# A change to a kernel

A Trainium2 kernel in raw Bass. Each change is traced through the code before it is run; then its result is given, and at the end why.

## The inputs

From the reference program:

~~~python
D_MODEL = 1024
BATCH = 1
SEQ = 256
DEPTH = 2
CHUNK = 64
EPS = 1e-6
POOL_WINDOWS = (2, 4, 8, 16)
POOL_GROUP = D_MODEL // 4
POOL_WIDTH = 4 * POOL_GROUP
SGU_LEN = 128
SGU_HEAD_DIM = 128
SGU_WIDTH = D_MODEL
SGU_HEADS = SGU_WIDTH // SGU_HEAD_DIM
GLA_HEADS = 4
GLA_KW = D_MODEL // 2
GLA_VW = D_MODEL
GLA_DK = GLA_KW // GLA_HEADS
GLA_DV = GLA_VW // GLA_HEADS
GLA_RANK = 16
GLA_TAU = 16.0
SB_HEAD_DIM = 128
SB_WIDTH = D_MODEL
SB_HEADS = SB_WIDTH // SB_HEAD_DIM
SB_QBLOCK = 128
EVEN_SIZES = (POOL_WIDTH, SGU_WIDTH, SGU_WIDTH, POOL_WIDTH + SGU_WIDTH)
ODD_SIZES = (GLA_KW, GLA_KW, GLA_VW, GLA_RANK, SB_WIDTH, SB_WIDTH, SB_WIDTH, GLA_VW + SB_WIDTH)
EVEN_IN = sum(EVEN_SIZES)
ODD_IN = sum(ODD_SIZES)
EVEN_MIX = POOL_WIDTH + SGU_WIDTH
ODD_MIX = GLA_VW + SB_WIDTH
N_EVEN = (DEPTH + 1) // 2
N_ODD = DEPTH // 2
DEPTH_2 = 1
MIX_WIDTH = D_MODEL
D_CONV = MIX_WIDTH // 2
D_SSM = MIX_WIDTH - D_CONV
CONV_HEAD_DIM = 64
CONV_HEADS = D_CONV // CONV_HEAD_DIM
def setup_inputs(seed=0):
    out = dict(first_inputs(seed))
    for name, value in second_inputs(seed + 1).items():
        if name != "x":
            out[name + "_2"] = value
    return out
def setup_inputs(seed=0):
    import zlib
    import numpy as np
    out = dict(_drawn_inputs(seed))
    spreads = {}
    factors = {'pool_scale': 4.191,
     'sgu_norm_g': 8.0,
     'sgu_b': 3.499,
     'gla_gate_b': 8.0,
     'gla_norm_g': 8.0,
     'ffn1_norm_2': 7.069,
     'lambda_re_2': 64.0,
     'lambda_im_2': 22.832,
     'log_dt_2': 26.8,
     'ssm_b_re_2': 32.608,
     'ssm_b_im_2': 33.008,
     'ssm_c_re_2': 34.808,
     'ssm_c_im_2': 32.248,
     'glu_b_2': 28.426,
     'out_norm_conv_2': 27.477,
     'out_norm_ssm_2': 24.925,
     'ffn2_norm_2': 8.0}
    for name, (base, spread) in spreads.items():
        noise = np.random.default_rng([zlib.crc32(name.encode()), seed]).standard_normal(out[name].shape)
        drawn = base * np.exp(spread * noise) if base else spread * noise
        out[name] = __import__('jax').numpy.asarray(drawn.astype(out[name].dtype))
    for name, factor in factors.items():
        out[name] = (out[name] * factor).astype(out[name].dtype)
    return out
~~~

## The kernel

This version passes the check below. Parts that the changes do not touch are left out, as marked.

~~~python
from contextlib import ExitStack
import numpy as np
import concourse.bass as bass
from concourse import mybir
F32 = mybir.dt.float32
F32R = mybir.dt.float32r
U32 = mybir.dt.uint32
I32 = mybir.dt.int32
ALU = mybir.AluOpType
ACT = mybir.ActivationFunctionType
MUL, ADD, SUB, MAX, MIN = ALU.mult, ALU.add, ALU.subtract, ALU.max, ALU.min
P = 128
T = 256
D = 1024
EPS = 1e-6
# ... lines 16 to 22 left out
AHEAD_H, AHEAD_L = 3, 2
WORDS = 20496
# ... lines 25 to 30 left out
C_ALL = 934
def constants():
# ... lines 33 to 39 left out
    ic = np.stack([1.0 / np.minimum(t + 1, w) for w in (2, 2, 4, 4, 8, 8, 16, 16)])
    c[:, C_IC:C_IC + 128] = ic.reshape(1, 128)
    c[:, C_T:C_T + T] = np.arange(T)
    c[:, C_I32:C_I32 + 32] = np.eye(P)[:, :32] + np.eye(P)[:, 32:64] + np.eye(P)[:, 64:96] + np.eye(P)[:, 96:]
    c[:, C_K] = 1.0
    c[:, C_K + 1] = np.pi / 2
    c[:, C_K + 2] = 0.0
# ... lines 47 to 53 stand in the diff
    def wait_ge(self, sem, value):
        if value > self.seen.get(sem.name, 0):
            self.seen[sem.name] = value
            self.e.wait_ge(sem, value)
    def step(self, ins):
        ins.then_inc(self.steps, 1)
        self.n += 1
# ... lines 61 to 76 left out
def idle(n):
    for _ in range(n):
        yield
def unit_list(I):
# ... lines 81 to 109 left out
    ew, ow, wi = I["even_in_w"][0], I["odd_in_w"][0], I["w_in_2"][0]
    a0, a1, a2 = I["ada_w"][0], I["ada_w"][1], I["w_mod_2"][0]
# ... lines 112 to 128 left out
    for j in EORD:
        if j == 0:
            units.append(("pool", I["pool_w"][0].rearrange("g (k p) n -> p (g k) n", p=P), 8, 256))
        cols(f"eg{j}", ew, 3072 + 256 * j)
    for i, j in enumerate(EORD):
        rows(f"eo{i}", I["even_out_w"][0], 256 * j)
# ... lines 135 to 147 left out
    for j in range(8):
        rows(f"oo{j}", I["odd_out_w"][0], 256 * j)
    weave(ada(a1, 2, 3) + ada(a2, 0, 4), at, 3)
    at = len(units)
    ffn("f1", I["ffn1_w_gate_2"][0], I["ffn1_w_up_2"][0], I["ffn1_w_down_2"][0])
# ... lines 153 to 156 left out
    cols("glu", I["glu_w_2"][0], 0, 512, 4)
    for j in range(4):
        rows(f"wo{j}", I["w_out_2"][0], 256 * j)
    at = len(units)
    ffn("f2", I["ffn2_w_gate_2"][0], I["ffn2_w_up_2"][0], I["ffn2_w_down_2"][0])
    weave(ada(a2, 8, 9), at)
    return units
def ada_places(units, tails):
# ... lines 165 to 182 left out
    for nm, *_ in units:
# ... lines 184 to 200 left out
def build(nc, I, out):
    ctx = ExitStack()
    with ctx:
        def sb(name, shape, dt=F32):
            return ctx.enter_context(nc.sbuf_tensor(name, shape, dt))
        def sem(name):
            return ctx.enter_context(nc.semaphore(name))
# ... lines 208 to 219 left out
        RS = sb("RS", [P, 64])
        RR = sb("RR", [P, 16])
        cst = sb("cst", [P, C_ALL])
        VC = sb("VC", [P, 300])
        MOD = sb("MOD", [P, 24 + 24 + 72])
        PC = sb("PC", [P, 64])
        ACC = sb("ACC", [P, 1024])
        AR = sb("AR", [P, WORDS])
        pacc = ctx.enter_context(nc.psum_tensor("pacc", [P, 8, T], F32))
        pw = [ctx.enter_context(nc.psum_tensor(f"pw{i}", [P, 512], F32)) for i in range(4)]
        def ar(off, n):
            return AR[:, off:off + n]
# ... lines 232 to 235 left out
        ident = cst[:, C_ID:C_ID + P]
        ones = cst[:, C_ONE:C_ONE + P]
        negU = cst[:, C_NU:C_NU + P]
        negones = cst[:, C_NONE:C_NONE + P]
        ic = v3(cst[:, C_IC:C_IC + P], 8)
        tvec = cst[:, C_T:C_T + T]
        one_c = cst[:, C_K:C_K + 1]
        hpi_c = cst[:, C_K + 1:C_K + 2]
        packs = [[("c", I["c"], 8), ("cond", I["cond_2"], 8)],
                 [("norm_g", I["norm_g"], 16), ("ada_b", I["ada_b"], 48),
                  ("pool_scale", I["pool_scale"], 8), ("sgu_norm_g", I["sgu_norm_g"], 8),
                  ("final_g", I["final_g"], 8), ("gla_gate_b", I["gla_gate_b"], 4),
                  ("gla_norm_g", I["gla_norm_g"], 8)],
                 [("b_mod", I["b_mod_2"], 72), ("ffn1_norm", I["ffn1_norm_2"], 8), ("mix_norm", I["mix_norm_2"], 8),
                  ("conv_w", I["conv_w_2"], 12), ("ssm_d", I["ssm_d_2"], 4), ("glu_b", I["glu_b_2"], 4),
                  ("out_norm_conv", I["out_norm_conv_2"], 4), ("out_norm_ssm", I["out_norm_ssm_2"], 4),
                  ("ffn2_norm", I["ffn2_norm_2"], 8)],
                 [("final_norm", I["final_norm_2"], 8), ("lam_re", I["lambda_re_2"], 16),
                  ("lam_im", I["lambda_im_2"], 16)]]
        VR = v3(AR[:, 0:4 * P], 4)
# ... lines 256 to 262 left out
        def col(name, i=0, n=1):
            return VC[:, rows[name] + i:rows[name] + i + n]
# ... lines 265 to 273 left out
        units = unit_list(I)
# ... lines 275 to 279 left out
        def ada_done(m):
            n = sum(x <= m for x in ADA_PE)
            return (s_adp, n) if m in ADA_PE else (s_ada, m + 1 - n)
# ... lines 283 to 286 left out
            src = units[g // 2][1]
            return len(src) if type(src) is list else 1
        def landed(g):
            return s_ring[g % RING], 16 * sum(loads(x) for x in range(g % RING, g + 1, RING))
        def first_bank(c, q):
            return f2(pacc[:, 4 * q + 2 * c:4 * q + 2 * c + 2, :])
        def first_acc(c, q):
# ... lines 294 to 299 stand in the diff
        d_sguw, d_sgub, d_glr, d_glw = sem("d_sguw"), sem("d_sgub"), sem("d_glr"), sem("d_glw")
        d_ssm = [sem(f"d_ssm{i}") for i in range(4)]
        s_dr = sem("s_dr")
        s_hi = sem("s_hi")
        s_lo = sem("s_lo")
        s_use = sem("s_use")
        s_ada = sem("s_ada")
# ... lines 307 to 312 left out
        s_xr = sem("s_xr")
        s_gs = sem("s_gs")
        s_x2 = sem("s_x2")
        s_fill = sem("s_fill")
        s_bank = [sem(f"s_bank{i}") for i in range(4)]
        s_sil = sem("s_sil")
        s_lam = sem("s_lam")
        s_rr = sem("s_rr")
# ... lines 321 to 370 left out
        XN = AR[:, 512:512 + 2048].rearrange("p (a n) -> p a n", a=2)
        XR = AR[:, 8192:8192 + 2048].rearrange("p (a n) -> p a n", a=2)
        E_SWR, E_SWT, E_BB = 17792, 16768, 18816
        GLW = [AR[32 * q:32 * q + 16, 19840:20096] for q in range(2)]
        swT, swR, bB = v3(ar(E_SWT, 1024), 8), v3(ar(E_SWR, 1024), 8), ar(E_BB, 1024)
        DTR = AR[0:16, 2560:2688]
        M0, M1, M2 = MOD[:, 0:24], MOD[:, 24:48], MOD[:, 48:120]
        SIL, sil_e = PC[:, 16:32], PC[:, 32:48]
        DTC, GS, EBL, HG, NGB = PC[:, 0:16], PC[:, 48:56], PC[:, 32:48], PC[:, 32:40], PC[:, 40:44]
        FG2 = RS[:, 16:32].rearrange("p (k e) -> p k e", e=2)
        fg = col("final_g", 0, 8)
# ... lines 382 to 391 left out
        GLT = [AR[32 * q:32 * q + 16, 4096:4352] for q in range(2)]
# ... lines 393 to 414 left out
        LC = v3(ar(20160, 16 * 12), 12)
# ... lines 416 to 424 left out
        LA_, TH, _, SN, CN, LT1, LT2, LT3, CFR, CFI, LX1, LX2 = (LC[:, i, :] for i in range(12))
# ... lines 426 to 439 left out
        L_EVEN, L_ODD, L_F1, L_MIX, L_F2 = range(5)
# ... lines 441 to 454 left out
        full, gone, place = {}, {"ada0": (s_mod, 3), "ada1": (s_mod, 4)}, {}
        block = ctx.enter_context(nc.Block())
        @block.tensor
        def _(eng):
            p = Eng(eng, s_pe)
            side = Side()
            bank_n, fill_n, order = [0] * 4, [0], [0, 1, 2, 3]
            bank_free = [()] * 4
            cur = [0]
            def open_(name, until=None, hold=False):
                b = order.pop(0)
                if not hold:
                    order.append(b)
                for mark in bank_free[b]:
                    p.wait_ge(*mark)
                if until is None:
                    bank_n[b] += 1
                    until = (s_bank[b], bank_n[b])
                bank_free[b] = until if isinstance(until, list) else [until]
                gone[name] = bank_free[b][0]
                place[name] = b
                return pw[b]
            def back(name):
                order.append(place[name])
            def close(ins, *names):
                ins.then_inc(s_fill, 1)
                fill_n[0] += 1
                for name in names:
                    full[name] = (s_fill, fill_n[0])
            def mm(o, a, b, start=True, stop=True):
                return eng.matmul(o, a, b, start=start, stop=stop, skip_group_check=True)
# ... lines 486 to 489 left out
            def warm(n, name):
                pb = open_(name, (s_fill, fill_n[0] + 1))
                for _ in range(n):
                    last = mm(pb[:, 0:P], ident, ones)
                close(last, name)
# ... lines 495 to 518 left out
            def mm3s(L, k, outs, stationary, start, stop):
                p.wait_ge(s_hh, 8 * L + k + 1)
                for i, (o, a) in enumerate(zip(outs, stationary)):
                    mm(o, a[0], hh[:, k, :], start[i], False)
                    mm(o, a[1], hh[:, k, :], False, False)
                p.wait_ge(s_hl, 8 * L + k + 1)
                for o, a in zip(outs, stationary):
                    last = mm(o, a[0], hl[:, k, :], False, stop)
                return last
            def cols_T(L, name, until=None):
                k, a = unit(name)
                pb = open_(name, until)
# ... lines 531 to 538 left out
            def wide(L, name, bks, r0):
                k, a = unit(name)
                for half in range(2):
                    H, Lo = piece(2 * k + half, a)
                    for kk in range(2):
                        hk = r0 + 2 * half + kk
                        p.wait_ge(s_hh, 8 * L + hk + 1)
                        for m, pb in enumerate(bks):
                            mm(pb[:, :], hh[:, hk, m * P:m * P + P], H[:, kk, :], hk == 0, False)
                            mm(pb[:, :], hh[:, hk, m * P:m * P + P], Lo[:, kk, :], False, False)
                        p.wait_ge(s_hl, 8 * L + hk + 1)
                        for m, pb in enumerate(bks):
                            last = mm(pb[:, :], hl[:, hk, m * P:m * P + P], H[:, kk, :], False, hk == 7)
                    last.then_inc(s_use, 1)
            def cols_N(L, tag):
                for c in range(2):
                    names = [f"{tag}{2 * c + m}" for m in range(2)]
                    bks = [open_(nm) for nm in names]
                    wide(L, names[0], bks, 0)
                    wide(L, names[1], bks, 4)
# ... lines 559 to 561 left out
            def stats(pb, w, i, at, first, stop):
                p.wait_ge(s_sq, at + 1)
                for m in range(2):
                    for r in (slice(0, 64), slice(64, P)):
                        last = mm(pb[r, P * m:P * m + 64], SQT[:, i, P * m + r.start:P * m + r.stop], w,
# ... lines 567 to 569 left out
            def spread(name, c, z, until=None, hold=False):
                pb = open_(name, until, hold)
                p.wait_ge(s_r, z)
                for m in range(2):
                    last = mm(pb[:, m * P:m * P + P], RS[:, c + m:c + m + 1].to_broadcast([P, P]), ident)
                close(last, name)
# ... lines 576 to 603 left out
            def finish(L, weights=None):
                st = {}
                def sums(q):
                    for k in (2 * q, 2 * q + 1):
                        w = ones[:, 0:64] if weights is None else weights[:, k, :].unsqueeze(2).to_broadcast([P, 2, 32])
                        stats(st["pb"][:, 0:256], w, k, SQ_FIN[L] + k, k == 0, k == 7)
                def tail(q, h):
                    if q == 0 and h == 0:
                        st["pb"] = open_(f"fin{L}", None, True)
# ... lines 613 to 622 left out
            def norm_mod(L, z):
                ada("tail " + TAIL[L - 1])
                back(f"fin{L - 1}")
                if L >= L_MIX:
                    warm(5, f"warm{L}a")
                spread(f"r{L}", 0, z, (s_u, 8 * L + 8), True)
                warm(4, f"warm{L}b")
                back(f"r{L}")
            n0, n1, n2, n3 = pack_n
            def ada_half(m, n=P):
                c, q, r, g = m // 4 % 2, m // 8, m % 4, 2 * ada_units[m // 2] + m % 2
                p.wait_ge(s_silu, 1)
                p.wait_ge(*landed(g))
                for j in range(4):
                    for e in range(2):
                        last = mm(first_bank(c, q)[:, j * P:j * P + n], slot(g)[:, 512 * e + j * P:512 * e + j * P + P],
                                  SIL[:, 2 * r + e:2 * r + e + 1].to_broadcast([P, n]),
                                  (c, q) not in begun and j == 0 and e == 0, False)
                last.then_inc(s_adp, 1)
                begun.add((c, q))
            begun = set()
            def ada_sum(c, q, name, n=P):
                for m in (8 * q + 4 * c + 3, 8 * q + 4 * c + 2, 8 * q + 4 * c + 1):
# ... lines 646 to 658 stand in the diff
                    for kk in range(2):
                        for m in range(2):
# ... lines 661 to 666 stand in the diff
                p.wait_ge(d_vec[i], n_vec[i])
                last = eng.transpose(pb[:, c0:c0 + n], VR[0:n, i, :], ident[0:n, 0:n])
                c0 += n
# ... lines 670 to 688 stand in the diff
            ada_half(14, 32)
            ada_sum(1, 1, "ada1", 32)
            wide(L_EVEN, "v1", bks[0:2], 4)
            wide(L_EVEN, "v3", bks[2:4], 4)
            for j in range(4):
                full[f"v{j}"] = used(f"v{j | 1}")
            p.wait_ge(d_cst, 16)
            p.wait_ge(d_sguw, 16)
            for q in range(2):
                pb = open_(f"sw{q}")
                for m in range(4):
                    last = eng.transpose(pb[:, m * P:m * P + P], swR[:, 4 * q + m, :], ident)
                close(last, f"sw{q}")
            for j in range(4):
                cols_T(L_EVEN, f"a{j}")
            for j in range(4):
                cols_T(L_EVEN, f"u{j}")
            p.wait_ge(s_vh, 2)
            p.wait_ge(s_swt, 1)
            for q in range(4):
                pb = open_(f"z{q}")
                for m in range(2):
                    h = 2 * q + m
                    for n in range(2):
                        last = mm(pb[:, m * T + n * P:m * T + n * P + P], VV[:, n, h * P:h * P + P], swT[:, h, :])
                close(last, f"z{q}")
            for j in EORD:
                if j == 0:
                    k, a = unit("pool")
                    for g in range(4):
# ... lines 719 to 721 left out
                        pb = open_(f"pool{g}")
# ... lines 723 to 727 left out
                        if g % 2 == 0:
                            close(last, f"pool{g}")
# ... lines 730 to 733 left out
                cols_T(L_EVEN, f"eg{j}")
            for j in range(8):
                out_rows(L_EVEN, f"eo{j}", Y_EVEN + j, j == 0, j == 7, finish(L_EVEN) if j == 7 else None)
            norm_mod(L_ODD, 2)
            cols_T(L_ODD, "qk0")
            pb = open_("gl")
# ... lines 740 to 742 left out
            close(last, "gl")
# ... lines 744 to 747 left out
            lws = [open_(f"lw{q}", (s_dmin, 2 * q + 2)) for q in range(2)]
            for m in range(2):
                for q in range(2):
                    last = mm(lws[q][:, m * T:m * T + T], GLW[q][:, m * P:m * P + P], GLT[q])
                    if m == 1:
                        close(last, f"lw{q}")
# ... lines 754 to 757 left out
            for blk in range(2):
                pb = open_(f"at{blk}")
                for h in range(4):
                    t0 = h * T + blk * P
                    mm(pb[:, h * P:h * P + P], T2[:, t0:t0 + P], GQ[:, t0:t0 + P])
                for h in range(4):
                    t0 = h * T + blk * P
                    last = mm(pb[0:64, h * P + 64:h * P + P], T3[:, t0:t0 + 64], GQ[:, t0 + 64:t0 + P])
                close(last, f"at{blk}")
# ... lines 767 to 770 left out
            pb = open_("kt")
            for h in range(4):
                last = eng.transpose(pb[:, h * P:h * P + P], KE[:, h, :], ident)
            close(last, "kt")
# ... lines 775 to 777 left out
            for q in range(2):
                pb = open_(f"st{q}", (s_st, 2 * q + 2))
                for m in range(2):
                    h = 2 * q + m
                    last = mm(pb[:, m * T:m * T + T], KT[:, h, :], GV[:, 0, h * T:h * T + T])
                close(last, f"st{q}")
# ... lines 784 to 788 left out
            for h in range(4):
                pb = open_(f"yc{h}")
                for v in range(2):
                    vs = slice(h * T + v * P, h * T + v * P + P)
                    for blk in range(2):
                        mm(pb[:, v * T + blk * P:v * T + blk * P + P], GV[:, blk, vs], AT[:, blk, h, :],
                           v == 0 and blk == 0, blk == 0)
                    last = mm(pb[:, v * T + P:v * T + T], ST[:, h, v * P:v * P + P], QS[:, h, :], False, True)
                close(last, f"yc{h}")
            cols_T(L_ODD, f"og{next(gates)}")
            cols_T(L_ODD, f"og{next(gates)}")
            pb = open_("gs")
            p.wait_ge(s_sq, 16)
            for e in range(2):
                for j in range(4):
                    mm(pb[32 * j:32 * j + 32, 0:T], ones[:, 0:32], SQT[:, 2 * j + e, :], e == 0, e == 1).then_inc(s_sqr, 1)
# ... lines 805 to 807 left out
            grs = [open_(f"gr{m}", None, True) for m in range(2)]
            p.wait_ge(s_r, 3)
            for q in range(2):
                if q == 1:
                    p.wait_ge(s_gra, 2)
                for m in range(2):
                    r = slice(64 * q + 32 * m, 64 * q + 32 * m + 1)
                    close(mm(grs[m][:, q * T:q * T + T], ones[r, :], SQT[r, 0, :]), f"gr{q}{m}")
# ... lines 816 to 831 left out
            def outs(h, pb):
# ... lines 833 to 835 left out
                mm(o[:, 128:256], SV_[:, 1, h * P:h * P + P], w[:, 256:384], False, True).then_inc(s_sbo, 1)
# ... lines 837 to 891 left out
            def ffn(L, tag, y0):
                def turn(blk):
                    pb = open_(f"{tag}t{blk}", (s_yl, y0 + blk + 1))
                    for m in range(2):
                        p.wait_ge(*gone[f"{tag}b{blk}{m}"])
                        for n in range(2):
                            last = eng.transpose(pb[:, n * T + m * P:n * T + m * P + P],
                                                 fbuf(blk, m)[:, n * P:n * P + P], ident)
                    close(last, f"{tag}t{blk}")
                for blk in range(12):
                    if blk < 11:
                        names = [f"{tag}b{blk}{m}" for m in range(2)]
                        bks = [open_(nm, None, True) for nm in names]
# ... lines 905 to 931 left out
            def s5_in(h):
                bks = [open_(f"si{h}{i}") for i in range(2)]
# ... lines 934 to 939 left out
                for i in range(2):
                    for n in range(8):
                        last = mm(bks[i][:, 64 * n:64 * n + 64], BIN[h][i][:, n, :], UR[:, 8 * h + n, :], n == 0, True)
                    close(last, f"si{h}{i}")
            def s5_out(h):
                pb = open_(f"sy{h}")
                p.wait_ge(s_tw, 4)
                p.wait_ge(s_tp, 15)
                for q in range(4):
                    for a in range(2):
                        n = 8 * h + 4 * a + q
                        mm(pb[64 * a:64 * a + 64, P * q:P * q + P], UR[:, n, :], TOEP[:, n, :], q == 0, False)
                p.wait_ge(s_shz, 1)
                for i in range(2):
                    p.wait_ge(s_sta, 2 * h + i + 1)
                    for q in range(4):
                        for a in range(2):
                            last = mm(pb[64 * a:64 * a + 64, P * q:P * q + P], SH[h][i][:, 4 * a + q, :],
                                      CL[i][:, 8 * h + 4 * a + q, 32:160], False, i == 1)
                close(last, f"sy{h}")
            def s5_turn(h):
                bks = [open_(f"yt{h}{a}") for a in range(2)]
                p.wait_ge(*gone[f"sy{h}"])
                for a in range(2):
                    r = slice(64 * a, 64 * a + 64)
                    for j in range(4):
                        last = eng.transpose(bks[a][:, 64 * j:64 * j + 64], SY[h][r, P * j:P * j + P], ident[r, r])
                    close(last, f"yt{h}{a}")
# ... lines 968 to 983 left out
            bks = [open_(f"gu{i}") for i in range(2)]
            for half in range(2):
# ... lines 986 to 988 left out
                for n in range(4):
                    for kk in range(2):
                        sl = slice(n * P, n * P + P)
                        last = mm3(bks[n // 2][:, (n % 2) * T:(n % 2) * T + T], (H[:, kk, sl], Lo[:, kk, sl]),
# ... lines 993 to 997 left out
                if half == 0:
                    pb = open_("cs")
                    for n in range(4):
                        stats(pb[:, 0:256], ones[:, 0:64], n, 32 + n, n == 0, n == 3)
                    full["cs"] = (s_sqr, sqr_n[0])
            full["gu0"] = full["gu1"] = used("glu")
            def ssm_sums():
                pb = open_("ss")
                for n in range(4):
                    stats(pb[:, 0:256], ones[:, 0:64], 4 + n, 36 + n, n == 0, n == 3)
# ... lines 1008 to 1016 left out
            warm(5, "warm5")
            for m in range(2):
                for q in range(2):
                    pb = open_(f"o{m}{q}")
# ... lines 1021 to 1024 left out
                    close(last, f"o{m}{q}")
            assert cur[0] == len(main)
        @block.scalar
        def _(eng):
# ... lines 1029 to 1031 left out
            def act(dst, src, func=ACT.Copy, **kw):
                return eng.activation(dst, src, func, **kw)
            def cut(n):
                while cut_n[0] < NPIECE and cut_n[0] <= n + AHEAD_H:
                    i = cut_n[0]
                    cut_n[0] += 1
                    s.wait_ge(s_use, i - NH + 1)
                    s.wait_ge(*landed(half_of(i)))
                    act(WH[:, i % NH, :], slot(half_of(i))).then_inc(s_hi, 1)
# ... lines 1041 to 1045 left out
            def pieces(name):
                k = unit(name)
                for h in range(2):
                    if h == 0 or name not in TAIL.values():
                        cut(2 * k + h)
                    side.run(side.rate)
            def cut_on(L):
                cut(2 * index[TAIL[L]] + 1)
            def evac(name, dst, **kw):
                s.wait_ge(*full[name])
                act(dst, pw[place[name]][:, :] if "src" not in kw else kw.pop("src"), **kw).then_inc(
                    s_bank[place[name]], 1)
# ... lines 1058 to 1061 left out
            def modulate(L, sh, ks=range(8)):
                for k in ks:
                    s.wait_ge(s_u, 8 * L + k + 1)
                    if L > 0:
                        s.wait_ge(*used(LAST_H[L]))
                    act(hh[:, k, :], SQT[:, k, :], ACT.Identity, bias=sh[:, k:k + 1]).then_inc(s_hh, 1)
            def squares(L, ns=range(8)):
                for n in ns:
# ... lines 1070 to 1077 stand in the diff
            act(sil_e[:, 0:8], col("c", 0, 8), ACT.Exp, scale=-1.0).then_inc(s_sil, 1)
            act(sil_e[:, 8:16], col("cond", 0, 8), ACT.Exp, scale=-1.0).then_inc(s_sil, 1)
            s.wait_ge(d_x, 16)
            for m in range(2):
                act(ar(8192 + 1024 * m, 1024), XN[:, m, :], ACT.Square, accum_out=RS[:, 6 + m:7 + m]).then_inc(s_x2, 1)
            for q in range(4):
                evac(f"xt{q}", xT[:, 2 * q:2 * q + 2, :], src=v3(pw[place[f"xt{q}"]][:, :], 2))
# ... lines 1085 to 1095 stand in the diff
                    act(SQT[:, k, :], SQT[:, k, :], scale=GS[:, k:k + 1]).then_inc(s_u, 1)
            s.wait_ge(s_gs, 1)
# ... lines 1098 to 1105 stand in the diff
            s.wait_ge(*gone["ada1"])
            modulate(L_EVEN, M0[:, 0:8], range(4, 8))
            eng.preload_act_table_set("silu_and_others")
            def v_squares():
                for m in range(2):
                    s.wait_ge(*gone["v3"])
# ... lines 1112 to 1114 left out
            for j in (0, 2, 1, 3):
                pieces(f"v{j}")
                if j % 2 == 1:
                    for m in range(2):
                        evac(f"v{j - 1 + m}", VV[:, m, 256 * j - 256:256 * j + 256])
            side.rate = 1
            side.gens.append(v_squares())
            for q in range(2):
                evac(f"sw{q}", swT[:, 4 * q:4 * q + 4, :], src=v3(pw[place[f"sw{q}"]][:, :], 4))
            for j in range(4):
                pieces(f"a{j}")
                evac(f"a{j}", AP_[:, 2 * j:2 * j + 2, 16:272], src=v3(pw[place[f"a{j}"]][:, :], 2))
            for j in range(4):
                pieces(f"u{j}")
                evac(f"u{j}", UU[:, 2 * j:2 * j + 2, :], src=v3(pw[place[f"u{j}"]][:, :], 2))
            s.wait_ge(d_glr, 16)
            act(f2(GRH[:, :, :]), f2(GRW[:, :, :])).then_inc(s_grh, 1)
            for j in EORD:
# ... lines 1133 to 1135 left out
                if j == 0:
                    k = unit("pool")
                    for g in range(4):
                        if g < 2:
                            yhigh(g + 2, f2(YP[:, 2 * g + 4:2 * g + 6, :]), (s_win, g + 3))
                        if g % 2 == 0:
                            cut(2 * k + g // 2)
                        pb = pw[place[f"pool{g}"]]
                        s.wait_ge(*full[f"pool{g}"])
                        act(YP[:, 2 * g, :], pb[:, 0:T], scale=col("pool_scale", 2 * g))
                        act(YP[:, 2 * g + 1, :], pb[:, T:2 * T], scale=col("pool_scale", 2 * g + 1)).then_inc(
# ... lines 1147 to 1151 left out
                evac(f"eg{j}", f2(GT[:, 2 * j:2 * j + 2, :]), func=ACT.Silu)
# ... lines 1153 to 1157 left out
            squares(L_EVEN)
            cut_on(L_EVEN)
            modulate(L_ODD, M1[:, 0:8])
            eng.preload_act_table_set("natural_log_exp_and_others")
            def decay():
                for q in range(2):
                    pb, e = pw[place[f"lw{q}"]], T4[:, 2 * q * T:2 * q * T + 2 * T]
                    s.wait_ge(*full[f"lw{q}"])
                    for m in range(2):
                        h = 2 * q + m
                        s.wait_ge(s_dmin, 2 * q + m)
                        act(T4[:, h * T:h * T + T], pb[:, m * T:m * T + T], ACT.Abs,
                            bias=col("gla_gate_b", h)).then_inc(s_dab, 1)
                    s.wait_ge(s_dab, 2 * q + 2)
                    s.wait_ge(*s.step(act(e, e, ACT.Exp, scale=-1.0)))
# ... lines 1173 to 1176 left out
                act(EBL.unsqueeze(2), BC[:, :, 63:64], ACT.Exp, scale=1.0 / 16).then_inc(s_ebl, 1)
                act(T2, T1, ACT.Exp, scale=-1.0 / 16).then_inc(s_e2, 1)
                yield
                act(T0, T1, ACT.Exp, scale=1.0 / 16).then_inc(s_e1, 1)
                yield
                s.wait_ge(s_dd, 1)
                act(T3, T3, ACT.Exp, scale=1.0 / 16).then_inc(s_e3, 1)
                yield
            for j in range(4):
# ... lines 1186 to 1192 left out
                evac(f"qk{j}", (GQ if j < 2 else GK)[:, (j % 2) * 512:(j % 2) * 512 + 512],
                     scale=float(P) ** -0.5 if j < 2 else 1.0)
            for j in range(4):
                pieces(f"gv{j}")
                if j % 2 == 1:
                    for m in range(2):
                        evac(f"gv{j - 1 + m}", GV[:, m, 256 * j - 256:256 * j + 256])
# ... lines 1200 to 1205 left out
            for blk in range(2):
                evac(f"at{blk}", AT[:, blk], src=v3(pw[place[f"at{blk}"]][:, :], 4))
            def gate(j):
                pieces(f"og{j}")
                evac(f"og{j}", f2(GT[:, 2 * j:2 * j + 2, :]), func=ACT.Silu)
            gate(0)
            evac("kt", KT, src=v3(pw[place["kt"]][:, :], 4))
            gate(1)
            gate(2)
            for h in range(4):
                evac(f"yc{h}", YC[:, 2 * h:2 * h + 2, :], src=v3(pw[place[f"yc{h}"]][:, :], 2))
# ... lines 1217 to 1223 left out
            for j in range(4):
                pieces(f"sv{j}")
                if j % 2 == 1:
                    for m in range(2):
                        evac(f"sv{j - 1 + m}", SV_[:, m, 256 * j - 256:256 * j + 256])
            def sq(q):
                pieces(f"sq{q}")
                evac(f"sq{q}", SQ_[:, 2 * q:2 * q + 2, :], src=v3(pw[place[f"sq{q}"]][:, :], 2),
                     scale=float(P) ** -0.5)
            def sk(q):
                pieces(f"sk{q}")
                evac(f"sk{q}", SK_[:, 2 * q:2 * q + 2, :], src=v3(pw[place[f"sk{q}"]][:, :], 2))
            def scores(h):
# ... lines 1237 to 1240 left out
                s.wait_ge(*s.step(act(e, e, ACT.Exp, scale=-1.0)))
                act(e, e, ACT.Ln, bias=one_c).then_inc(s_sc, 1)
            def weights(h):
                s.wait_ge(*full[f"sw_{h}"])
                act(SBE[h % 2], pw[place[f"sc{h}"]][:, 0:384], ACT.Exp).then_inc(s_bank[place[f"sc{h}"]], 1)
# ... lines 1246 to 1272 left out
            def zeros(off, n):
                act(ar(off, n), one_c.to_broadcast([P, n]), scale=0.0).then_inc(s_tz, 1)
            def s5_prep():
# ... lines 1276 to 1282 left out
                for i in range(2):
                    s.wait_ge(d_ssm[2 + i], 16)
                    act(CM[i].rearrange("p (m e n) -> p m e n", m=4, e=2),
                        CR[i].unsqueeze(2).to_broadcast([P, 4, 2, 64])).then_inc(s_cm, 1)
# ... lines 1287 to 1319 left out
                act(MK, RS[:, 32:48].unsqueeze(2).to_broadcast([P, 16, 64]), ACT.Exp, scale=4.0).then_inc(s_mk, 1)
# ... lines 1321 to 1366 left out
            def win(nm, mid=None):
# ... lines 1368 to 1373 left out
                elif nm[1] == "b":
                    evac(nm, f2(BG[j]))
                    if j == 0:
                        s.wait_ge(*gone["wv0"])
                        for n in range(2):
                            act(YCV[:, n, :], ZP[:, n, 2:258], scale=col("conv_w", 8 + n)).then_inc(s_c2, 1)
# ... lines 1380 to 1444 left out
            def times_norm(ks):
                for k in ks:
                    act(FX[:, k, :], xT[:, k, :], scale=col("final_norm", k)).then_inc(s_fx, 1)
# ... lines 1448 to 1454 left out
            for m in range(2):
                s.wait_ge(*full[f"o{m}0"])
                act(OUT[:, m, 0:512], pw[place[f"o{m}0"]][:, :], scale=RS[:, m:m + 1]).then_inc(
                    s_bank[place[f"o{m}0"]], 1)
        @block.vector
        def _(eng):
# ... lines 1461 to 1464 left out
            def cut(n):
                while low_n[0] < NPIECE and low_n[0] <= n + AHEAD_L:
                    i = low_n[0]
                    low_n[0] += 1
                    v.wait_ge(s_use, i - NL + 1)
                    v.wait_ge(s_hi, i + 1)
                    tt(WL[:, i % NL, :], slot(half_of(i)), WH[:, i % NH, :].bitcast(F32), SUB).then_inc(s_lo, 1)
            def ada(key, a=0, b=99):
                for what, c in plan.get(key, ())[a:b]:
# ... lines 1474 to 1487 left out
                    elif what == "add":
                        v.wait_ge(*full[f"ada{c}"])
                        b = place[f"ada{c}"]
                        bias = col("ada_b", 8 * c, 8) if c < 6 else col("b_mod", 8 * (c - 6), 8)
# ... lines 1492 to 1499 left out
            def pieces(name, mid=None):
                k, todo = unit(name), len(plan.get(name, ()))
                for h in range(2):
                    cut(2 * k + h)
# ... lines 1504 to 1513 left out
            def rsqrt(dst, src, scale, w, t, bank=None, signal=True, eps=EPS):
                a = ts(t, src, scale * R_S, eps * R_S, MUL, ADD)
                if bank is None:
                    v.wait_ge(*v.step(a))
                else:
                    a.then_inc(s_bank[place[bank]], 1)
                    v.wait_ge(*gone[bank])
                return newton(dst, w, t, signal)
# ... lines 1522 to 1536 left out
            def norm(L):
                pb = pw[place[f"fin{L}"]]
                v.wait_ge(*full[f"fin{L}"])
                return rsqrt(RS[:, 0:2], pb[:, 0:256:128], 1.0 / D, RS[:, 2:4], RS[:, 4:6], f"fin{L}")
            def mod_cols(c, m, gname, goff=0):
                v.wait_ge(s_hl, 8 * mods[0])
                v.wait_ge(*gone[f"ada{c + 1}"])
                v.wait_ge(*v.step(stt(out=GS, in0=m[:, 8:16], scalar=1.0, in1=col(gname, goff, 8), op0=ADD, op1=MUL)))
                v.wait_ge(*gone[f"ada{c}"])
            mods = [0]
            def modulate(L, m):
                mods[0] += 1
                rb = pw[place[f"r{L}"]][:, 0:T]
                v.wait_ge(*full[f"r{L}"])
                for k in range(9):
                    if k < 8:
                        stt(out=SQT[:, k, :], in0=xT[:, k, :], scalar=GS[:, k:k + 1], in1=rb,
                            op0=MUL, op1=MUL).then_inc(s_u, 1)
                    if k > 0:
                        q = k - 1
                        v.wait_ge(s_hh, 8 * L + q + 1)
                        stt(out=hl[:, q, :], in0=SQT[:, q, :], scalar=m[:, q:q + 1], in1=hh[:, q, :].bitcast(F32),
                            op0=ADD, op1=SUB).then_inc(s_hl, 1)
# ... lines 1560 to 1567 left out
            def first_half(m):
                g, acc = 2 * ada_units[m // 2] + m % 2, first_acc(m // 4 % 2, m // 8)
                v.wait_ge(*landed(g))
                for e in range(2):
                    src, wc = slot(g)[:, 512 * e:512 * e + 512], SIL[:, 2 * (m % 4) + e:2 * (m % 4) + e + 1]
                    if m % 4 == 0 and e == 0:
                        a = ts(acc, src, wc, None, MUL)
                    else:
                        if e == 0:
                            v.wait_ge(s_ada, ada_done(m)[1] - 1)
                        a = stt(out=acc, in0=src, scalar=wc, in1=acc, op0=MUL, op1=ADD)
                    if e == 0:
                        v.wait_ge(*v.step(a))
                    else:
                        a.then_inc(s_ada, 1)
            def first_add(c, q, name):
                to = 8 - 8 * c + 4 * q
                v.wait_ge(*full[name])
                tt(MOD[:, to:to + 4].unsqueeze(2), v3(first_bank(c, q), 4)[:, :, 0:1],
                   col("ada_b", to, 4).unsqueeze(2), ADD).then_inc(s_mod, 1)
            def first_scale(q):
                v.wait_ge(s_mod, 2 * q + 1)
                stt(out=GS[:, 4 * q:4 * q + 4], in0=M0[:, 8 + 4 * q:12 + 4 * q], scalar=1.0,
                    in1=col("norm_g", 4 * q, 4), op0=ADD, op1=MUL).then_inc(s_gs, 1)
            def first_lows(ks):
                for k in ks:
                    v.wait_ge(s_u, k + 1)
                    v.wait_ge(s_hh, k + 1)
                    stt(out=hl[:, k, :], in0=SQT[:, k, :], scalar=M0[:, k:k + 1], in1=hh[:, k, :].bitcast(F32),
                        op0=ADD, op1=SUB).then_inc(s_hl, 1)
            n0, n1, n2, n3 = pack_n
            v.wait_ge(*full["vc0"])
            eng.tensor_copy(VC[:, 0:n0], pw[place["vc0"]][:, 0:n0]).then_inc(s_bank[place["vc0"]], 1)
            v.wait_ge(s_sil, 2)
            v.wait_ge(*v.step(ts(sil_e, sil_e, 1.0, None, ADD)))
            v.wait_ge(*v.step(eng.reciprocal(sil_e, sil_e)))
            v.step(tt(SIL[:, 8:16], sil_e[:, 8:16], col("cond", 0, 8), MUL))
# ... lines 1605 to 1610 stand in the diff
                s_bank[place["vc1"]], 1)
            v.wait_ge(d_vec[3], n_vec[3])
            eng.tensor_copy(DTR.rearrange("p (e n) -> p e n", e=2),
                            AR[0:16, 2688:2690].unsqueeze(2).to_broadcast([16, 2, 64])).then_inc(s_lam, 1)
            first_half(4)
# ... lines 1616 to 1637 stand in the diff
            first_half(15)
            first_add(1, 1, "ada1")
            cut(4 - AHEAD_L)
            v.wait_ge(*gone["ada1"])
            first_lows(range(4, 8))
            def v_norm():
                yield from idle(2)
                v.wait_ge(s_vsq, 2)
                r = rsqrt(PC[:, 58:60], PC[:, 56:58], 1.0 / D, PC[:, 60:62], PC[:, 62:64], signal=False)
# ... lines 1647 to 1686 left out
            for q in range(4):
                pb = pw[place[f"z{q}"]]
                v.wait_ge(*full[f"z{q}"])
                for m in range(2):
                    h = 2 * q + m
                    a = stt(out=v3(TMP[m][:, 0:T], 2), in0=v3(pb[:, m * T:m * T + T], 2), scalar=col("sgu_norm_g", h),
                            in1=bB[:, h * P:h * P + P].unsqueeze(1).to_broadcast([P, 2, P]), op0=MUL, op1=ADD)
# ... lines 1694 to 1699 left out
            for i, j in enumerate(EORD):
# ... lines 1701 to 1704 left out
                if j == 0:
                    k = unit("pool")
                    ada("pool")
                    for g in range(4):
                        if g < 2:
                            ylow(g + 2, f2(YP[:, 2 * g + 4:2 * g + 6, :]))
                        if g % 2 == 0:
                            cut(2 * k + g // 2)
# ... lines 1713 to 1731 left out
            update(L_EVEN, M0[:, 16:24])
            norm(L_EVEN)
            ada("tail eo7")
            mod_cols(3, M1, "norm_g", 8)
            modulate(L_ODD, M1[:, 0:8])
            def decay():
                for q in range(2):
                    pb = pw[place[f"lw{q}"]]
                    for m in range(2):
                        h = 2 * q + m
                        v.wait_ge(s_dab, h + 1)
                        ts(T0[:, h * T:h * T + T], pb[:, m * T:m * T + T], col("gla_gate_b", h), 0.0,
# ... lines 1744 to 1754 left out
                tt(T3.rearrange("p (c n) -> p c n", n=64), BC[:, :, 63:64].to_broadcast([P, 16, 64]), BC,
# ... lines 1756 to 1780 left out
            tt(KE[:, :, 0:64], T3.rearrange("p (h n) -> p h n", h=4)[:, :, 0:64],
               EBH[:, :, 1:2].to_broadcast([P, 4, 64]), MUL).then_inc(s_ked, 1)
            tt(QS[:, :, 64:P], GQ.rearrange("p (h n) -> p h n", h=4)[:, :, P + 64:T],
               EBH[:, :, 2:3].to_broadcast([P, 4, 64]), MUL).then_inc(s_ked, 1)
# ... lines 1785 to 1838 left out
            tt(FG2[:, :, 1:2], fg.unsqueeze(2), fg.unsqueeze(2), MUL).then_inc(s_fg, 1)
# ... lines 1840 to 1851 left out
            v.wait_ge(*v.step(ts(t4[:, 2:4].unsqueeze(2), pm[:, :, 1:2], R_S / D, None, MUL)))
# ... lines 1853 to 1866 left out
            def s5_coefs():
                lre, lim = col("lam_re", 0, 16), col("lam_im", 0, 16)
                v.wait_ge(*v.step(tt(TH, lim, DTC, MUL)))
# ... lines 1870 to 1877 left out
                v.wait_ge(s_rr, 1)
# ... lines 1879 to 1882 left out
                v.wait_ge(*v.step(tt(Q[:, 1, :], SN, RR[:, :], MUL)))
# ... lines 1884 to 1947 left out
            def s5_tables():
                v.wait_ge(*v.step(tt(TX, tvec.rearrange("p (c s) -> p s c", s=4)[:, 0:1, :].to_broadcast([P, 16, 64]),
# ... lines 1950 to 1960 left out
            def s5_skip():
                x = v3(XP[0][:, 0:512], 16)
                v.wait_ge(s_dr, 1)
                v.wait_ge(*v.step(tt(x, cst[:, C_I32:C_I32 + 32].unsqueeze(1).to_broadcast([P, 16, 32]),
# ... lines 1965 to 2110 left out
            ts(NGB, col("glu_b", 0, 4), 0.5, None, MUL).then_inc(s_nb, 1)
# ... lines 2112 to 2132 left out
            rsqrt(RS[:, 0:2], pw[place["cs"]][:, 0:256:128], 1.0 / 512, RS[:, 2:4], RS[:, 4:6], "cs")
            cut(2 * k)
            scale_half(YCV, "cr", "out_norm_conv")
            ylow(Y_C0, f2(YCV[:, 0:2, :]))
            cut(2 * k + 1)
# ... lines 2138 to 2148 left out
            rsqrt(RS[:, 0:2], pw[place["ss"]][:, 0:256:128], 1.0 / 512, RS[:, 2:4], RS[:, 4:6], "ss", eps=16 * EPS)
# ... lines 2150 to 2159 left out
            modulate(L_F2, M2[:, 48:56])
# ... lines 2161 to 2164 left out
            for m in range(2):
                b = place[f"o{m}1"]
                v.wait_ge(*full[f"o{m}1"])
                v.wait_ge(*z)
                ts(OUT[:, m, 512:1024], pw[b][:, :], RS[:, m:m + 1], None, MUL).then_inc(s_bank[b], 1)
        @block.gpsimd
        def _(eng):
            g = Eng(eng, s_g)
# ... lines 2173 to 2178 stand in the diff
            g.wait_ge(*landed(21))
            eng.dma_start(cst[:, 2 * P:], I["consts"][:, 2 * P:]).then_inc(d_cst, 16)
            eng.dma_start(swR, I["sgu_w"].rearrange("o h t s -> t (o h) s")).then_inc(d_sguw, 16)
            eng.dma_start(bB, I["sgu_b"].rearrange("o h t -> o (h t)").to_broadcast([P, 1024])).then_inc(d_sgub, 16)
            eng.dma_start(GRW[:, :, :], I["odd_in_w"][0, :, 2048:2064].rearrange("(k p) n -> p k n", p=P)).then_inc(
                d_glr, 16)
            for q in range(2):
                eng.dma_start(GLW[q], I["gla_gate_w"][0, :, q * T:q * T + T]).then_inc(d_glw, 16)
# ... lines 2187 to 2207 left out
            for i, nm in enumerate(("ssm_b_re_2", "ssm_b_im_2")):
                eng.dma_start(BR[i], I[nm][0].rearrange("(j e) p c -> (e p) j c", e=2)).then_inc(d_ssm[i], 16)
            for i, nm in enumerate(("ssm_c_re_2", "ssm_c_im_2")):
                eng.dma_start(CR[i], I[nm][0].rearrange("(m g) c p -> (g c) m p", g=8)).then_inc(d_ssm[2 + i], 16)
            g.wait_ge(s_mk, 1)
            eng.memset(MK[:, :, 0:1], 0.0).then_inc(s_mz, 1)
            g.wait_ge(s_tw, 4)
            eng.memset(ZP[:, :, 0:2], 0.0).then_inc(s_zp, 1)
        @block.sync
        def _(eng):
# ... lines 2218 to 2223 stand in the diff
                    old = g - RING
                    if old in piece_at:
                        y.wait_ge(s_lo, piece_at[old] + 1)
                    elif old in ada_at:
                        y.wait_ge(*ada_done(ada_at[old]))
                    if type(src) is list:
# ... lines 2230 to 2248 left out
def kernel(**inputs):
# ... lines 2250 to 2254 left out
    given["consts"] = constants()
# ... lines 2256 to 2258 left out
    out = nc.dram_tensor("out_0", (1, T, D), F32, kind="ExternalOutput").ap()
# ... lines 2260 to 2262 left out
~~~

## The check

Each version is built for the chip and then run in the instruction-level simulator with its race detector on. The run must end, and the outputs must be finite and agree with the reference within bounds. A version can fail by a data race, a semaphore race, a deadlock, NaN or inf, wrong values, a read of memory that it has not written, or a refusal by the build. The simulator fills memory that was never written with NaN and refuses most reads of bytes that still belong to an earlier tile. The race detector takes semaphore waits and drains, with what follows from them, as order. Queue order serves between TensorE's matmuls and transposes, except in the row-tile case below; on another engine it does not order a compute instruction's write after an earlier compute instruction's read, whatever the distance. It also counts as data races, when nothing orders them, two engines on one PSUM bank and 32-partition quadrant, reads included; two matmuls from different row tiles of one tiling mode into one bank and quadrant; and two Pool instructions in which different Q7 cores both read or both write the same 16 partitions, the cores being counted from each operand's start partition. A wait on an engine's compute instruction covers its earlier compute instructions. Most reads of SBUF or PSUM bytes last written under another tensor's name are refused, padding included.

## Change 1, to the kernel above

~~~diff
--- before.py
+++ after.py
@@ -47,7 +47,7 @@
     c[:, C_K + 3] = 0.0
     return c
 EORD = (4, 5, 6, 7, 0, 1, 2, 3)
-ADA_PE = (1, 3, 6, 11, 13, 14)
+ADA_PE = (1, 3, 6, 13, 14)
 class Eng:
     def __init__(self, e, steps):
         self.e, self.steps, self.n, self.seen = e, steps, 0, {}
@@ -294,6 +294,7 @@
             return (ACC[:, :], ACC2)[c][:, 512 * q:512 * q + 512]
         def half_of(n):
             return 2 * main[n // 2] + n % 2
+        s_one = sem("s_one")
         d_id, d_cst, d_x = sem("d_id"), sem("d_cst"), sem("d_x")
         d_vec = [sem(f"d_vec{a}") for a in range(4)]
         n_vec = [16 * len(pk) for pk in packs[:3]] + [16 * (len(packs[3]) + 1)]
@@ -646,13 +647,17 @@
                     p.wait_ge(*ada_done(m))
                 for j in range(4):
                     last = mm(first_bank(c, q)[:, j * P:j * P + n], first_acc(c, q)[:, j * P:j * P + P], ones[:, 0:n],
-                              False, True)
+                              (c, q) not in begun and j == 0, True)
                 close(last, name)
+            p.wait_ge(s_one, 1)
+            pb = open_("warm", (s_fill, fill_n[0] + 1))
+            for _ in range(12):
+                last = mm(pb[:, 0:P], ones, ones)
+            close(last, "warm")
             p.wait_ge(d_id, 16)
             p.wait_ge(d_vec[0], n_vec[0])
             pb = open_("vc0")
             close(eng.transpose(pb[:, 0:n0], VR[0:n0, 0, :], ident[0:n0, 0:n0]), "vc0")
-            ada_half(1)
             def turn(x, name):
                 for q in range(4):
                     pb = open_(f"{name}{q}")
@@ -661,6 +666,9 @@
                             last = eng.transpose(pb[:, kk * T + m * P:kk * T + m * P + P],
                                                  x[:, m, (2 * q + kk) * P:(2 * q + kk) * P + P], ident)
                     close(last, f"{name}{q}")
+            p.wait_ge(d_x, 16)
+            turn(XN, "xt")
+            ada_half(1)
             pb = open_("vc1")
             c0 = 0
             for i, n in ((1, n1), (2, n2), (3, n3)):
@@ -670,19 +678,16 @@
             close(last, "vc1")
             ada_half(3)
             ada_sum(0, 0, "ada0a")
-            p.wait_ge(d_x, 16)
-            turn(XN, "xt")
-            ada_half(6)
-            p.wait_ge(s_xr, 2)
-            turn(XR, "xr")
             pb = open_("dt")
             p.wait_ge(s_lam, 1)
             close(eng.transpose(pb[:, 0:16], DTR, ident[0:16, 0:16]), "dt")
+            p.wait_ge(s_xr, 2)
+            turn(XR, "xr")
+            ada_half(6)
             ada_sum(1, 0, "ada1a")
-            warm(8, "warm0a")
-            bks = [open_(f"v{j}") for j in range(4)]
-            wide(L_EVEN, "v0", bks[0:2], 0)
-            ada_half(11, 32)
+            bks = [open_(f"v{j}") for j in range(2)]
+            wide(L_EVEN, "v0", bks, 0)
+            bks += [open_(f"v{j}") for j in range(2, 4)]
             wide(L_EVEN, "v2", bks[2:4], 0)
             ada_half(13, 32)
             ada_sum(0, 1, "ada0", 32)
@@ -1070,8 +1075,7 @@
                     s.wait_ge(s_x, X_FIN[L] + n + 1)
                     act(SQT[:, n, :], xT[:, n, :], ACT.Square).then_inc(s_sq, 1)
             pack_loads(eng.dma_start, 0, d_vec[0])
-            eng.dma_start(cst[:, 0:2 * P], I["consts"][:, 0:2 * P]).then_inc(d_id, 16)
-            eng.dma_start(XN, I["x"].rearrange("o (a p) n -> p (o a) n", p=P)).then_inc(d_x, 16)
+            eng.dma_start(cst[:, 0:P], I["consts"][:, 0:P]).then_inc(d_id, 16)
             pack_loads(eng.dma_start, 1, d_vec[1])
             eng.preload_act_table_set("exp_and_others")
             s.wait_ge(*gone["vc0"])
@@ -1085,11 +1089,11 @@
             s.wait_ge(s_r, 1)
             for m in range(2):
                 act(XR[:, m, :], XN[:, m, :], scale=RS[:, m:m + 1]).then_inc(s_xr, 1)
-            for q in range(4):
+            def turned(q):
                 evac(f"xr{q}", SQT[:, 2 * q:2 * q + 2, :], src=v3(pw[place[f"xr{q}"]][:, :], 2))
             evac("dt", DTC, src=pw[place["dt"]][:, 0:16], func=ACT.Exp)
-            s.wait_ge(s_lam, 2)
-            act(RR[:, :], RS[:, 32:48], ACT.Exp).then_inc(s_rr, 1)
+            turned(0)
+            turned(1)
             def scaled(ks):
                 for k in ks:
                     s.wait_ge(*gone[f"xr{k // 2}"])
@@ -1098,8 +1102,14 @@
             scaled(range(4))
             cut(-AHEAD_H)
             s.wait_ge(s_mod, 2)
-            modulate(L_EVEN, M0[:, 0:8], range(4))
+            modulate(L_EVEN, M0[:, 0:8], range(2))
+            cut(1 - AHEAD_H)
+            modulate(L_EVEN, M0[:, 0:8], range(2, 4))
+            turned(2)
+            turned(3)
             cut(3 - AHEAD_H)
+            s.wait_ge(s_lam, 2)
+            act(RR[:, :], RS[:, 32:48], ACT.Exp).then_inc(s_rr, 1)
             s.wait_ge(s_gs, 2)
             scaled(range(4, 8))
             cut(4 - AHEAD_H)
@@ -1605,6 +1615,9 @@
             tt(SIL[:, 0:8], sil_e[:, 0:8], col("c", 0, 8), MUL).then_inc(s_silu, 1)
             v.wait_ge(s_silu, 1)
             first_half(0)
+            mods[0] += 1
+            v.wait_ge(s_x2, 2)
+            rsqrt(RS[:, 0:2], RS[:, 6:8], 1.0 / D, RS[:, 2:4], RS[:, 4:6])
             first_half(2)
             v.wait_ge(*full["vc1"])
             eng.tensor_copy(VC[:, n0:n0 + n1 + n2 + n3], pw[place["vc1"]][:, 0:n1 + n2 + n3]).then_inc(
@@ -1616,22 +1629,21 @@
             v.wait_ge(*gone["vc1"])
             first_add(0, 0, "ada0a")
             first_scale(0)
-            mods[0] += 1
-            v.wait_ge(s_x2, 2)
-            rsqrt(RS[:, 0:2], RS[:, 6:8], 1.0 / D, RS[:, 2:4], RS[:, 4:6])
             first_half(5)
             first_half(7)
-            v.wait_ge(*gone["dt"])
-            tt(RS[:, 32:48], col("lam_re", 0, 16), DTC, MUL).then_inc(s_lam, 1)
             first_add(1, 0, "ada1a")
             cut(-AHEAD_L)
             v.wait_ge(s_mod, 2)
-            first_lows(range(4))
-            cut(2 - AHEAD_L)
+            first_lows(range(2))
+            cut(1 - AHEAD_L)
+            first_lows(range(2, 4))
             first_half(8)
             cut(3 - AHEAD_L)
+            v.wait_ge(*gone["dt"])
+            tt(RS[:, 32:48], col("lam_re", 0, 16), DTC, MUL).then_inc(s_lam, 1)
             first_half(9)
             first_half(10)
+            first_half(11)
             first_half(12)
             first_add(0, 1, "ada0")
             first_scale(1)
@@ -2173,6 +2185,7 @@
             def mask(ap, heads, how):
                 return eng.affine_select(out=ap, in_=ap, compare_op=how, fill=0.0, base=0,
                                          pattern=([[0, heads]] if heads else []) + [[1, P]], channel_multiplier=-1)
+            eng.memset(ones, 1.0).then_inc(s_one, 1)
             pack_loads(eng.dma_start, 2, d_vec[2])
             pack_loads(eng.dma_start, 3, d_vec[3])
             eng.dma_start(AR[0:16, 2688:2690], I["log_dt_2"].rearrange("o (j e) -> (o j) e", e=2)).then_inc(d_vec[3], 16)
@@ -2218,6 +2231,7 @@
             y = Eng(eng, None)
             piece_at = {half_of(n): n for n in range(NPIECE)}
             ada_at = {2 * i + h: 2 * m + h for m, i in enumerate(ada_units) for h in range(2)}
+            eng.dma_start(XN, I["x"].rearrange("o (a p) n -> p (o a) n", p=P)).then_inc(d_x, 16)
             for i, (nm, src, k, n) in enumerate(units):
                 for h in range(2):
                     g = 2 * i + h
~~~

### Trace

1. Hunks in order.
- `ADA_PE` loses 11, which renumbers `s_ada`/`s_adp`.
- New semaphore `s_one`.
- `ada_sum` gets a computed start flag. New twelve-matmul "warm" in `pw`, after `s_one`.
- PE: `turn(XN)` moves ahead of `ada_half(1)`. "dt" and xr move around `ada_half(6)`. `warm0a` and `ada_half(11, 32)` go. v2/v3 open after `wide` of v0.
- Scalar: the id DMA shrinks to `cst[:, 0:P]` and the x DMA leaves. xr evacuations split into `turned(0..3)`. `RR` moves later and piece cuts are finer.
- Vector: `rsqrt` moves up, the `lam_re` product moves down, lows are split, `first_half(11)` is added.
- Pool: memset of `ones`, `s_one` +1.
- Sync: x DMA first, `d_x` +16.

2. Renumbering. PE halves are 1, 3, 6, 13, 14, giving `s_adp` 1 to 5, in the PE's program order. Vector halves are 0, 2, 4, 5, 7, 8, 9, 10, 11, 12, 15. `m + 1 - n` gives 1, 2, 3, 4, 5, 6, 7, 8, 9, 10, 11 (m=11: 12-3=9; m=12: 13-3=10; m=15: 16-5=11). The vector calls run in that order. `first_half(11)` waits `s_ada` 8 before reading its accumulator, which is half 10's count. Sync reuses slots through the same `ada_done`, so its target for 11 is (s_ada, 9). Counts agree.

3. Does group (0,1) still start correctly with no PE half? m=8..11 give c=0, q=1, all on Vector now. `ada_sum(0, 1, "ada0", 32)` finds (0,1) outside `begun`, so j=0 has start True and j=1..3 False. `first_bank(0,1)` is `pacc[:, 4:6, :]`, 512 fp32, one bank. The Trainium skill's PSUM page says a first matmul clears the bits of the whole bank over the written quadrants, and the output covers 128 partitions. So j=1..3 overwrite on clear bits. Groups (0,0), (1,0), (1,1) were begun by halves 1, 6 and 13, so their sums keep start False. The sum waits 11, 10, 9, hence `s_ada` 9. `first_add` reads only column 0 of each j, inside the 32 written. Closed.

4. `ones`. The PE reads it first in warm, behind `p.wait_ge(s_one, 1)`, and `eng.memset(ones, 1.0).then_inc(s_one, 1)` writes it as fp32 in `cst`. The offsets `C_ID` and `C_ONE` are in left-out lines. The old DMA of 0:2P, with `d_id` guarding `ident`, and the Pool DMA of 2P: fit ident at 0 and ones at P. The three writes are then disjoint and cover all columns. Every printed reader of `ones` is a PE matmul after that wait. GpSimd may write SBUF.

5. Banks by hand, order 0,1,2,3. "warm" b0, until (s_fill, 1). vc0 b1 (n=1). xt0 b2, xt1 b3, xt2 b0 (waits s_fill 1, n=1), xt3 b1 (waits s_bank1 ≥1, the vc0 copy; n=2). vc1 b2 waits ≥1 (xt0), n=2. dt b3 waits ≥1 (xt1), n=2. xr0 b0 ≥1; xr1 b1 ≥2; xr2 b2 ≥2 (vc1); xr3 b3 ≥2 (dt). v0 b0 ≥2 (xr0), v1 b1 ≥3 (xr1), v2 b2 ≥3 (xr2), v3 b3 ≥3 (xr3). The old sequence also put v0 to v3 on 0 to 3, so later places do not shift. Each evacuation precedes the PE's next write of that bank, so two engines do not meet in one. Where a bank's semaphore takes increments from both Vector and Scalar (vc0 then xt3; xt0 then vc1; vc1 then xr2), the PE waits between them.

6. Can the new order deadlock at the start? PE: xt needs `d_x` (sync, issued first, no wait), and xt3 needs the vc0 copy, which Vector does first. Scalar: vc0, sil, `d_x`, squares (`s_x2` 2), xt evacuations, then `s_r` 1. Vector: vc0, `s_sil`, SIL, half 0, `s_x2` 2, rsqrt, half 2, full vc1. The squares need no Vector result beyond vc0, so `rsqrt` finishes. PE vc1 needs the xt0 evacuation. `ada_sum(0,0)` needs `s_ada` 2. dt needs `s_lam` 1, which Vector gives after the vc1 copy. xr needs `s_xr` 2, which Scalar gives before it waits on dt. xr3 needs the dt evacuation, which Scalar does before `turned(0)`. No cycle.

7. The middle. Scalar: dt, turned 0 and 1, `s_gs` 1, scaled 0..3 (each waits `gone` of xr0 or xr1), piece 0, `s_mod` 2, hh 0 and 1, piece 1, hh 2 and 3, turned 2 and 3, pieces 2 and 3, `s_lam` 2, RR, `s_gs` 2. Vector: halves 5 and 7, the ada1a add (`s_mod` 2), low piece 0 (`s_hi` 1), lows 0 and 1, low piece 1 (`s_hi` 2), lows 2 and 3, half 8, low pieces 2 and 3 (`s_hi` 3, 4), then `gone["dt"]` and `s_lam` 2. Scalar reaches piece 3 before it waits for `s_lam` 2, and Vector needs nothing of RR there. Suspicion: pieces 2 and 3 may wait `s_use`, since NH and NL are left out. The PE's v0 needs only xr0/xr1 evacuated, hh and hl up to 4 and pieces 0 and 1, all issued earlier on both engines; even a wait for `s_use` 2 is met. Closed.

8. Was opening v2 late needed? xr2 and xr3 are now evacuated after hh 3. v2/v3 open after `wide` of v0, so v0 is not held by `turned(2)`. After v2: half 13, `ada_sum(0,1)` at `s_ada` 9. Vector gets there through halves 9, 10, 11, which need only landings and the dt evacuation. `first_scale(1)` then gives `s_gs` 2 and frees Scalar for scaled 4..7.

9. Ring. RING and the weave are left out. Half 8 is now ahead of low pieces 2 and 3. Half 11 is consumed between 10 and 12 on Vector, matching the order of indices. Half 1 or 6, later on the PE, waits only on work shown to finish in step 6. No consumer is seen waiting for a load behind its own release.

10. Same-engine hazards. `rsqrt` uses RS 0:2, 2:4, 4:6 and reads RS 6:8 after `s_x2`; half 2 waits `s_ada` 1 before reading ACC. Half 12 begins with `ts` on another accumulator. The `lam_re` product reads VC after `gone["vc1"]` and DTC after `gone["dt"]`. RR reads RS 32:48 behind `s_lam` 2, and its reader keeps `s_rr`. `turned(2)` and `turned(3)` write SQT 4..7 while Vector reads SQT 0..3. `scaled(4..7)` waits their bank counts. `mods[0]` is still 1 before `mod_cols`.

11. XN. Both printed readers, the PE transposes and Scalar, wait `d_x` 16, so the change of queue is harmless. The later overwriter of AR 512:2560 is not printed. The PE read moved earlier, and Scalar's read still precedes the xr transposes through `s_xr`.

12. Weighing. No fault found. The riskiest new access is the start matmul of group (0,1) reading `ones` and ACC. It closes on `p.wait_ge(s_one, 1)` and `p.wait_ge(*ada_done(m))`, with one start clearing the bank. What remains is the unseen ring layout and constant offsets. The forecast is a pass.

Verdict before the run: it passes the check (chance of passing: 83 in 100).

### Result

The version passed the check. It also gave the right result on a Trainium2 chip.

## Why change 1 passed

A near version deadlocked:

~~~text
DeadlockException: Deadlock detected!
simulate(): machine quiescent with 7 timeline(s) still parked — deadlock:
  Core 0: PE waits for ACT, ACT waits for DVE, DVE waits for PE.
  Core 0: PE is stuck at I-196 (EventSemaphore, just before kernel.py:486): s_bank3 (Sem144) is 2 and must be >= 3. ACT I-7330 (Activation, kernel.py:1038) would add 1, but comes 21 instructions after I-7298, where ACT is stuck; 40 more instructions would add to it.
  Core 0: ACT is stuck at I-7298 (EventSemaphore, just before kernel.py:1038): s_gs (Sem138) is 1 and must be >= 2. DVE I-8943 (TensorScalarPtr, kernel.py:1600) would add 1, but comes 1 instruction after I-8941, where DVE is stuck.
[cut]
~~~

From that version to this one (the hunks that bear on the fault; 3 others are left out):

~~~diff
--- before.py
+++ after.py
@@ -679,4 +679,7 @@
             ada_half(3)
             ada_sum(0, 0, "ada0a")
+            pb = open_("dt")
+            p.wait_ge(s_lam, 1)
+            close(eng.transpose(pb[:, 0:16], DTR, ident[0:16, 0:16]), "dt")
             p.wait_ge(s_xr, 2)
             turn(XR, "xr")
@@ -685,7 +688,4 @@
             bks = [open_(f"v{j}") for j in range(2)]
             wide(L_EVEN, "v0", bks, 0)
-            pb = open_("dt")
-            p.wait_ge(s_lam, 1)
-            close(eng.transpose(pb[:, 0:16], DTR, ident[0:16, 0:16]), "dt")
             bks += [open_(f"v{j}") for j in range(2, 4)]
             wide(L_EVEN, "v2", bks[2:4], 0)
@@ -1092,4 +1092,5 @@
             def turned(q):
                 evac(f"xr{q}", SQT[:, 2 * q:2 * q + 2, :], src=v3(pw[place[f"xr{q}"]][:, :], 2))
+            evac("dt", DTC, src=pw[place["dt"]][:, 0:16], func=ACT.Exp)
             turned(0)
             turned(1)
@@ -1107,5 +1108,4 @@
             turned(2)
             turned(3)
-            evac("dt", DTC, src=pw[place["dt"]][:, 0:16], func=ACT.Exp)
             cut(3 - AHEAD_H)
             s.wait_ge(s_lam, 2)
~~~

The place that could most easily have broken is the bank rotation in `pw`. From `v0` to `v3` the PE makes four opens and no other, so each takes its own bank. In the passing version "dt" is opened before `turn(XR, "xr")`, so bank 3 serves xt1, dt, xr3, v3. v3's wait for `s_bank3` 3 is then met by the evacuation in `turned(3)`, which comes before Scalar's `s.wait_ge(s_gs, 2)`.

In the near version dt stood between v1 and v2. Bank 3 then served xt1, xr0, v0, v3, so v3 needed v0's evacuation. That is the reported wait: `s_bank3` is 2 and must be >= 3. Scalar evacuates v0 only after `s_gs` 2. Vector gives that in `first_scale(1)`, behind `first_add(0, 1, "ada0")`, likely where DVE is stuck (the message is cut). "ada0" is closed by the PE only after v2 and v3. That closes the cycle.

The deciding rule comes from the code: `open_` waits for the last holder of its bank. With dt now on bank 3 before xr3, `evac("dt", ...)` must also come before `turned(3)`, and it does. The first matmul of group (0,1) is a separate risk, kept right by `(c, q) not in begun and j == 0`.

The trace in hindsight. The forecast was right. Step 5 decided it: "v3 b3 ≥3 (xr3)" recounts correctly (xt1 1, dt 2, xr3 3), and steps 6 to 8 show those evacuations are reached. Step 8 credits the late opening of v2 and v3 but does not note that an open between v1 and v2 would put v3 on v0's bank; step 12 names the start matmul as riskiest instead. Steps 4, 9 and 11 rested on left-out offsets, ring layout and later writers of XN; the result settles these for the checked run.

To carry over. When an open of a rotating PSUM bank is moved, recount the rotation and name whose evacuation each later wait needs. Then check that this evacuation does not itself depend on work the PE issues after that open.
